# A change to a kernel

A Trainium2 kernel in Tile. Each change is traced through the code before it is run; then its result is given, and at the end why.

## The inputs

From the reference program:

~~~python
D_MODEL = 1024
BATCH = 1
SEQ = 512
DEPTH = 2
GRID_W = 64
CTX_LEN = 256
N_EVEN = (DEPTH + 1) // 2
N_ODD = DEPTH // 2
HEAD_DIM_A = 64
E_A = D_MODEL
HEADS_A = E_A // HEAD_DIM_A
E_B = D_MODEL
LORA_W = 64
LORA_A = 64
SHORT_CONV = 3
E_C = 2 * D_MODEL
CONF_CONV = 31
PROJ_EVEN = 4 * E_A + 4 * E_B
EVEN_SPLITS = [E_A, 2 * E_A, 3 * E_A, 4 * E_A, 4 * E_A + E_B, 4 * E_A + 2 * E_B, 4 * E_A + 3 * E_B]
RMS_EPS = 1e-6
LN_EPS = 1e-5
GN_EPS = 64e-5
kernel_name = "hybrid_rwkv7_shortconv_conformer_dit"
_drawn_inputs = setup_inputs
def setup_inputs(seed: int = 0) -> dict:
    key = jax.random.key(seed)
    ks = iter(jax.random.split(key, 40))
    nrm = lambda shape, s: jax.random.normal(next(ks), shape, jnp.float32) * s
    uni = lambda shape, lo, hi: jax.random.uniform(next(ks), shape, jnp.float32, lo, hi)
    D = D_MODEL
    return {
        "x": nrm((BATCH, SEQ, D), 1.0),
        "c": nrm((BATCH, D), 1.0),
        "ctx": nrm((BATCH, CTX_LEN, D), 1.0),
        "c_ctx": nrm((D,), 1.0),
        "mod_w": nrm((DEPTH, D, 3 * D), 0.5 * D ** -0.5),
        "mod_b": nrm((DEPTH, 3 * D), 0.01),
        "g_pre": 1.0 + nrm((DEPTH, D), 0.02),
        "g_post": 1.0 + nrm((DEPTH, D), 0.02),
        "ev_w_in": nrm((N_EVEN, D, PROJ_EVEN), D ** -0.5),
        "ev_w_out": nrm((N_EVEN, E_A + E_B, D), (E_A + E_B) ** -0.5),
        "ev_mu_rkv": uni((N_EVEN, 3, E_A), 0.0, 1.0),
        "ev_mu_wa": uni((N_EVEN, 2, D), 0.0, 1.0),
        "ev_w0": uni((N_EVEN, 2, E_A), -6.0, -0.5),
        "ev_w1": nrm((N_EVEN, 2, D, LORA_W), D ** -0.5),
        "ev_w2": nrm((N_EVEN, 2, LORA_W, E_A), 0.5 * LORA_W ** -0.5),
        "ev_a0": nrm((N_EVEN, 2, E_A), 0.1),
        "ev_a1": nrm((N_EVEN, 2, D, LORA_A), D ** -0.5),
        "ev_a2": nrm((N_EVEN, 2, LORA_A, E_A), 0.5 * LORA_A ** -0.5),
        "ev_k_k": 0.85 + nrm((N_EVEN, E_A), 0.05),
        "ev_k_a": 1.0 + nrm((N_EVEN, E_A), 0.05),
        "ev_r_k": nrm((N_EVEN, 2, HEADS_A, HEAD_DIM_A), 0.1),
        "ev_lnx_w": 1.0 + nrm((N_EVEN, E_A), 0.02),
        "ev_lnx_b": nrm((N_EVEN, E_A), 0.01),
        "ev_sc_w": nrm((N_EVEN, SHORT_CONV, E_B), SHORT_CONV ** -0.5),
        "od_w_in": nrm((N_ODD, D, 3 * E_C), D ** -0.5),
        "od_dw_w": nrm((N_ODD, CONF_CONV, E_C), CONF_CONV ** -0.5),
        "od_dw_b": nrm((N_ODD, E_C), 0.01),
        "od_ln_w": 1.0 + nrm((N_ODD, E_C), 0.02),
        "od_ln_b": nrm((N_ODD, E_C), 0.01),
        "od_w_out": nrm((N_ODD, E_C, D), E_C ** -0.5),
    }
def setup_inputs(seed=0):
    import zlib
    import numpy as np
    out = dict(_drawn_inputs(seed))
    spreads = {}
    factors = {'mod_b': 3.266,
     'g_pre': 3.867,
     'g_post': 6.965,
     'ev_mu_wa': 3.896,
     'ev_w1': 6.425,
     'ev_w2': 6.448,
     'ev_a0': 7.632,
     'ev_k_k': 22.088,
     'ev_k_a': 2.817,
     'ev_lnx_w': 200.0,
     'ev_lnx_b': 200.0,
     'od_dw_b': 8.0,
     'od_ln_w': 133.541,
     'od_ln_b': 200.0,
     'ctx': 3.237,
     'c_ctx': 7.036}
    for name, (base, spread) in spreads.items():
        noise = np.random.default_rng([zlib.crc32(name.encode()), seed]).standard_normal(out[name].shape)
        drawn = base * np.exp(spread * noise) if base else spread * noise
        out[name] = __import__('jax').numpy.asarray(drawn.astype(out[name].dtype))
    for name, factor in factors.items():
        out[name] = (out[name] * factor).astype(out[name].dtype)
    return out
~~~

## The kernel

This version passes the check below. Parts that the changes do not touch are left out, as marked.

~~~python
import math
from contextlib import ExitStack
import concourse.bass as bass
import concourse.tile as tile
from concourse import mybir
from concourse._compat import with_exitstack
F32 = mybir.dt.float32
F32R = mybir.dt.float32r
AF = mybir.ActivationFunctionType
ALU = mybir.AluOpType
PSUM = bass.MemoryType.PSUM
DRAM = bass.MemoryType.DRAM
P = 128
D = 1024
KT = 8
SEQ = 512
CTX = 256
TOK = CTX + SEQ
NPAIR = 8
CH = 64
NCTX = CTX // CH
NLAT = SEQ // CH
# ... lines 23 to 26 left out
KAPPA = math.exp(-0.5)
# ... lines 28 to 36 left out
def kernel_body(ctx: ExitStack, tc: tile.TileContext, I: dict, out: bass.AP):
    nc = tc.nc
    V, S, G, T = nc.vector, nc.scalar, nc.gpsimd, nc.tensor
    def mm(o, lhsT, rhs, start, stop):
        T.matmul(o, lhsT, rhs, start=start, stop=stop)
    def mm3(o, ah, al, bh, bl, start, stop):
        T.matmul(o, ah, bh, start=start, stop=False)
        T.matmul(o, ah, bl, start=False, stop=False)
        T.matmul(o, al, bh, start=False, stop=stop)
    cp = ctx.enter_context(tc.tile_pool(name="cp", bufs=1))
    dp = ctx.enter_context(tc.tile_pool(name="dp", bufs=1, space=DRAM))
    def const(name, shape, dt=F32):
# ... lines 49 to 55 stand in the diff
    epsr = const("epsr", [P, 3])
    G.memset(ones, 1.0)
    G.memset(epsr[:, 0:1], RMS_EPS)
    G.memset(epsr[:, 1:2], LN_EPS)
# ... lines 60 to 66 stand in the diff
        "g_pre0": I["g_pre"][0], "mod_b0": I["mod_b"][0], "c": I["c"][0], "c_ctx": I["c_ctx"],
        "mu_wa": I["ev_mu_wa"][0], "mu_rkv": I["ev_mu_rkv"][0], "w0": I["ev_w0"][0],
        "a0": I["ev_a0"][0], "k_k": I["ev_k_k"][0], "k_a": I["ev_k_a"][0], "r_k": I["ev_r_k"][0],
        "lnx_w": I["ev_lnx_w"][0], "lnx_b": I["ev_lnx_b"][0], "sc_w": I["ev_sc_w"][0],
        "mod_b1": I["mod_b"][1], "g_pre1": I["g_pre"][1], "g_post": I["g_post"],
        "ln_w": I["od_ln_w"][0], "ln_b": I["od_ln_b"][0],
# ... lines 73 to 78 left out
        for nm, n in grp:
            colpos[nm] = (gi, off, n)
            off += n
    def col(nm, j, n=1):
        gi, off, _ = colpos[nm]
        return colt[gi][:, off + j : off + j + n]
    s2 = const("s2", [P, KT, 2])
# ... lines 86 to 88 left out
    modc1 = const("modc1", [P, 24])
    gsc1 = const("gsc1", [P, 8])
    tanhT = const("tanhT", [P, TOK])
    xaT = const("xaT", [P, TOK])
    ysp = dp.tile([16, P, SEQ], F32, tag="ysp", name="ysp")
    w_in = I["ev_w_in"][0]
    with ExitStack() as l0:
        hpool = l0.enter_context(tc.tile_pool(name="hpool", bufs=1))
# ... lines 97 to 108 stand in the diff
            for j in range(2):
                nc.sync.dma_start(tokt[:, j, :], I["ctx"][0, j * P : (j + 1) * P, :])
            for j in range(4):
                nc.sync.dma_start(tokt[:, 2 + j, :], I["x"][0, j * P : (j + 1) * P, :])
            for gi, grp in enumerate((COLS_A, COLS_B, COLS_C)):
                rows = sp.tile([P, P], F32, tag=f"rows{gi}", name=f"rows{gi}")
                n_all = 0
                for nm, n in grp:
                    src = colsrc[nm]
                    while len(src.shape) > 1:
                        src = src.flatten() if False else src.rearrange(
                            "a b -> (a b)" if len(src.shape) == 2 else "a b c -> (a b c)")
                    nc.scalar.dma_start(rows[n_all : n_all + n, :], src.rearrange("(a b) -> a b", b=P))
                    n_all += n
                pt = ps_at(f"rowsT{gi}")
                T.transpose(pt[:, :n_all], rows[:n_all, :], ident[:n_all, :n_all])
# ... lines 125 to 136 stand in the diff
                                   in1=col("g_pre0", 0, 8).unsqueeze(2).to_broadcast([P, 8, 2]),
                                   op0=ALU.add, op1=ALU.mult)
            ss = sp.tile([P, 6], F32, tag="ss", name="ss")
            junk = sp.tile([P, D], F32, tag="junk", name="junk")
            for j in range(6):
                S.activation(junk, tokt[:, j, :], AF.Square, accum_out=ss[:, j : j + 1])
            rs = sp.tile([P, 6], F32, tag="rs", name="rs")
            S.activation(rs, ss, AF.Sqrt, bias=epsr[:, 0:1], scale=1.0 / D)
# ... lines 145 to 157 left out
            for z in range(2):
                nc.scalar.dma_start(w1c[:, :, z, :], I["ev_w1"][0, z].rearrange("(k p) r -> p k r", p=P))
                nc.scalar.dma_start(a1c[:, :, z, :], I["ev_a1"][0, z].rearrange("(k p) r -> p k r", p=P))
            pwl, pal = ps_mm("pwl"), ps_mm("pal")
            pwc = ps_at("pwc")
            for kt in range(KT):
                hp = sp2.tile([P, 772], F32, tag="hp", name=f"hp{kt}")
                for c0 in (0, 257, 771):
                    G.memset(hp[:, c0 : c0 + (2 if c0 == 257 else 1)], 0.0)
                for (z, o0, n, d0) in ((1, 0, CTX, 1), (0, CTX, SEQ, 259)):
# ... lines 168 to 176 stand in the diff
                for (zi, nm, w, pl) in ((0, "w", w1c, pwl), (1, "a", a1c, pal)):
                    xw = sp2.tile([P, 770], F32, tag="xw" + nm, name=f"xw{nm}{kt}")
                    V.scalar_tensor_tensor(out=xw, in0=dh, scalar=col("mu_wa", zi * 8 + kt), in1=hp[:, 1:771],
                                           op0=ALU.mult, op1=ALU.add)
                    lhs = w[:, kt].rearrange("p a b -> p (a b)")
                    mm(pl, lhs, xw[:, 258:770], kt == 0, kt == KT - 1)
                    mm(pwc[:, zi * CTX : (zi + 1) * CTX], lhs, xw[:, 0:CTX], kt == 0 and zi == 0, kt == KT - 1 and zi == 1)
            S.activation(tanhT[:, 0:CTX], pwc[:, 0:CTX], AF.Tanh)
# ... lines 185 to 308 stand in the diff
                    V.tensor_scalar(out=bon, in0=kd, scalar1=col("r_k", p), scalar2=None, op0=ALU.mult)
                elif lat:
# ... lines 311 to 338 stand in the diff
                        pav = pa[:, : 4 * wdt].rearrange("p (c x) -> p c x", x=wdt)
# ... lines 340 to 365 stand in the diff
            G.memset(X.rearrange("p s t -> p (s t)")[:, 0:1024:33], 1.0)
            for i in range(30, 0, -1):
                m = 31 - i
                tv = tmp[:, : i * m].rearrange("p (a b) -> p a b", b=m)
# ... lines 370 to 530 stand in the diff
            return lp.tile(shape, dt, tag=name, name=name)
        gg = big("gg", [P, 2, D])
        h1h = big("h1h", [P, KT, SEQ], F32R)
        h1l = big("h1l", [P, KT, SEQ], F32R)
        x1d = dp.tile([4, P, D], F32, tag="x1d", name="x1d")
        def w2k(name, dt=F32R):
            return lp.tile([P, 512], dt, tag="w2k", name=name, bufs=40)
        def split(src, name):
            raw = lp.tile([P, 512], F32, tag="raw", name=name + "r", bufs=6)
            dst = raw if len(src.shape) == 2 else raw.rearrange("p (k c) -> p k c", c=src.shape[2])
# ... lines 541 to 545 left out
        with ExitStack() as mo:
            mps = mo.enter_context(tc.tile_pool(name="mps", bufs=1, space=PSUM))
            mp1 = mps.tile([P, 32], F32, tag="mp1", name="mp1")
            for kt in range(KT):
                for q in range(4):
                    mw = lp.tile([P, D], F32, tag="xr", name=f"mw1_{kt}{q}", bufs=8)
                    src = I["mod_w"][0, :, 2048:3072] if q == 0 else I["mod_w"][1, :, (q - 1) * D : q * D]
# ... lines 553 to 563 left out
            for j in range(4):
                pg = mps.tile([P, 512], F32, tag="pg", name=f"pgb{j}", bufs=2)
# ... lines 566 to 606 left out
        cps = l1.enter_context(tc.tile_pool(name="cps", bufs=1, space=PSUM))
# ... lines 608 to 697 left out
        for j in range(16):
# ... lines 699 to 701 left out
            for half in range(2):
                wh, wl = split(src[:, 4 * half : 4 * half + 4, :], f"wz{j}{half}")
                for k in range(4):
                    kt = 4 * half + k
# ... lines 706 to 715 left out
        for mp_ in range(2):
            acc = [[pm_(f"f{mp_}{i}{n}") for n in range(2)] for i in range(2)]
            for j in range(16):
                yh, yl = ys[j]
                for n in range(2):
                    wh, wl = split(w2[j * P : (j + 1) * P, n * 512 : n * 512 + 512], f"wf{mp_}{j}{n}")
# ... lines 722 to 730 left out
def _consts():
    import numpy as np
    f = np.float32
    ident = np.eye(P, dtype=f)
    blk = np.zeros((P, P), f)
# ... lines 736 to 740 left out
    for half in range(2):
# ... lines 742 to 748 left out
    scm = np.ones((P, NLAT * 66), f)
# ... lines 750 to 764 left out
        fwd[r + 1], ker[r + 1] = xr, gi - gr
        fwd[r + 2], ker[r + 2] = xi, gr + gi
        inv[:, r] = yr + yi
        inv[:, r + 1] = yi
        inv[:, r + 2] = -yr
# ... lines 770 to 776 stand in the diff
        "ev_mu_wa", "ev_w0", "ev_w1", "ev_w2", "ev_a0", "ev_a1", "ev_a2", "ev_k_k", "ev_k_a", "ev_r_k",
        "ev_lnx_w", "ev_lnx_b", "ev_sc_w", "od_w_in", "od_dw_w", "od_dw_b", "od_ln_w", "od_ln_b", "od_w_out"]
def kernel(**inputs):
    import numpy as _np
    import concourse.bacc as _bacc
# ... lines 782 to 797 left out
~~~

## The check

Each version is built for the chip and then run in the instruction-level simulator with its race detector on. The run must end, and the outputs must be finite and agree with the reference within bounds. A version can fail by a data race, a semaphore race, a deadlock, NaN or inf, wrong values, a read of memory that it has not written, or a refusal by the build. The simulator fills memory that was never written with NaN and refuses most reads of bytes that still belong to an earlier tile. Tile gives a tile its slot at its first write; tiles of one tag take their slots in the order in which the code first writes them, while other ready work may be reordered; a deadlock over slots is found when the kernel is built. The race detector takes semaphore waits and drains, with what follows from them, as order. Queue order serves between TensorE's matmuls and transposes, except in the row-tile case below; on another engine it does not order a compute instruction's write after an earlier compute instruction's read, whatever the distance. It also counts as data races, when nothing orders them, two engines on one PSUM bank and 32-partition quadrant, reads included; two matmuls from different row tiles of one tiling mode into one bank and quadrant; and two Pool instructions in which different Q7 cores both read or both write the same 16 partitions, the cores being counted from each operand's start partition. A wait on an engine's compute instruction covers its earlier compute instructions. Most reads of SBUF or PSUM bytes last written under another tensor's name are refused, padding included.

## Change 1, to the kernel above

~~~diff
--- before.py
+++ after.py
@@ -49,7 +49,7 @@
         return cp.tile(shape, dt, tag=name, name=name)
     ident = const("ident", [P, P])
     blk = const("blk", [P, P])
-    blkm = const("blkm", [P, P])
+    ctr = const("ctr", [P, P])
     maskE = const("maskE", [P, 2, P])
     scm = const("scm", [P, NLAT * 66])
     ones = const("ones", [P, P])
@@ -60,7 +60,7 @@
     G.memset(epsr[:, 2:3], GN_EPS)
     nc.sync.dma_start(ident, I["ident"])
     nc.scalar.dma_start(blk, I["blk"])
-    nc.scalar.dma_start(blkm, I["blkm"])
+    nc.scalar.dma_start(ctr, I["ctr"])
     nc.scalar.dma_start(maskE, I["maskE"])
     nc.scalar.dma_start(scm, I["scm"])
     colsrc = {
@@ -97,12 +97,12 @@
         wp = l0.enter_context(tc.tile_pool(name="wp", bufs=2))
         ps = l0.enter_context(tc.tile_pool(name="ps", bufs=1, space=PSUM))
         def ps_mm(name):
-            return ps.tile([P, 512], F32, tag="mm", name=name, bufs=3)
+            return ps.tile([P, 512], F32, tag="mm", name=name, bufs=2)
         def ps_at(name):
             return ps.tile([P, 512], F32, tag="at", name=name, bufs=2)
-        hh = hpool.tile([P, KT, TOK], F32R, tag="hh", name="hh")
-        hl = hpool.tile([P, KT, TOK], F32R, tag="hl", name="hl")
-        with ExitStack() as st:
+        hlat = tuple(hpool.tile([P, KT, SEQ], F32R, tag=t, name=t) for t in ("hlh", "hll"))
+        def start(hch, hcl):
+            st = ExitStack()
             sp = st.enter_context(tc.tile_pool(name="sp", bufs=1))
             sp2 = st.enter_context(tc.tile_pool(name="sp2", bufs=2))
             tokt = sp.tile([P, 6, D], F32, tag="tokt", name="tokt")
@@ -125,12 +125,14 @@
                 V.tensor_copy(colt[gi], pt[:, :n_all])
             S.activation(s2[:, :, 0], col("c", 0, 8), AF.Silu)
             S.activation(s2[:, :, 1], col("c_ctx", 0, 8), AF.Silu)
-            mp = ps.tile([P, 16, 2], F32, tag="uh", name="mp")
+            mp = ps.tile([P, 16, 2], F32, tag="uh0", name="mp")
             for kt in range(KT):
-                mw = sp2.tile([P, 2048], F32, tag="mw", name=f"mw{kt}", bufs=3)
-                nc.gpsimd.dma_start(mw, I["mod_w"][0, kt * P : (kt + 1) * P, 0:2048])
-                for j in range(16):
-                    mm(mp[:, j, :], mw[:, j * P : (j + 1) * P], s2[:, kt, :], kt == 0 and j == 0, kt == KT - 1 and j == 15)
+                for q in range(2):
+                    mw = sp2.tile([P, D], F32, tag="mw", name=f"mw{kt}{q}", bufs=5)
+                    nc.gpsimd.dma_start(mw, I["mod_w"][0, kt * P : (kt + 1) * P, q * D : (q + 1) * D])
+                    for j in range(8):
+                        mm(mp[:, 8 * q + j, :], mw[:, j * P : (j + 1) * P], s2[:, kt, :],
+                           kt == 0 and q == 0 and j == 0, kt == KT - 1 and q == 1 and j == 7)
             V.tensor_tensor(out=modc0, in0=mp, in1=col("mod_b0", 0, 16).unsqueeze(2).to_broadcast([P, 16, 2]),
                             op=ALU.add)
             V.scalar_tensor_tensor(out=gsc0, in0=modc0[:, 8:16, :], scalar=1.0,
@@ -168,9 +170,9 @@
                     V.tensor_scalar(out=hp[:, d0 : d0 + n], in0=xT[:, kt, o0 : o0 + n],
                                     scalar1=gsc0[:, kt, z : z + 1], scalar2=modc0[:, kt, z : z + 1],
                                     op0=ALU.mult, op1=ALU.add)
-                    S.copy(hh[:, kt, o0 : o0 + n], hp[:, d0 : d0 + n])
-                    V.tensor_tensor(out=hl[:, kt, o0 : o0 + n], in0=hp[:, d0 : d0 + n], in1=hh[:, kt, o0 : o0 + n],
-                                    op=ALU.subtract)
+                    dh_, dl_ = (hch, hcl) if z else hlat
+                    S.copy(dh_[:, kt, :], hp[:, d0 : d0 + n])
+                    V.tensor_tensor(out=dl_[:, kt, :], in0=hp[:, d0 : d0 + n], in1=dh_[:, kt, :], op=ALU.subtract)
                 dh = sp2.tile([P, 770], F32, tag="dh", name=f"dh{kt}")
                 G.tensor_tensor(out=dh, in0=hp[:, 0:770], in1=hp[:, 2:772], op=ALU.add)
                 V.scalar_tensor_tensor(out=dh, in0=dh, scalar=0.5, in1=hp[:, 1:771], op0=ALU.mult, op1=ALU.subtract)
@@ -185,124 +187,129 @@
             S.activation(tanhT[:, CTX:], pwl, AF.Tanh)
             S.copy(xaT[:, 0:CTX], pwc[:, CTX : 2 * CTX])
             S.copy(xaT[:, CTX:], pal)
-        wk = l0.enter_context(tc.tile_pool(name="wk", bufs=1))
-        def persist(name, shape):
-            return wk.tile(shape, F32, tag=name, name=name)
-        raw = persist("raw", [P, SEQ + 2])
-        cx = persist("cx", [P, NLAT, 66])
-        sg = persist("sg", [P, NLAT, 66])
-        Nt = persist("Nt", [P, 32, 32])
-        TT = persist("TT", [P, 32, 64])
-        H0 = persist("H0", [P, NPAIR, 2, P])
-        omu = persist("omu", [P, 24])
-        hmu = persist("hmu", [P, 24])
-        oka = persist("oka", [P, 8])
-        G.memset(raw[:, 0:1], 0.0)
+            st.close()
+        cvp = l0.enter_context(tc.tile_pool(name="cvp", bufs=1))
+        cx = cvp.tile([P, NLAT, 66], F32, tag="cx", name="cx")
+        H0 = cvp.tile([P, NPAIR, 2, P], F32, tag="H0", name="H0")
+        omu = cvp.tile([P, 24], F32, tag="omu", name="omu")
+        hmu = cvp.tile([P, 24], F32, tag="hmu", name="hmu")
+        hka = cvp.tile([P, 8], F32, tag="hka", name="hka")
+        oka = cvp.tile([P, 8], F32, tag="oka", name="oka")
+        hcol = cvp.tile([P, 80], F32, tag="hcol", name="hcol")
         G.memset(cx[:, :, 0:66:65], 0.0)
-        G.memset(sg[:, :, 0:66:65], 0.0)
-        G.memset(Nt, 0.0)
-        G.memset(TT, 0.0)
-        uh = ps.tile([P, 512], F32, tag="uh", name="uh", bufs=1)
-        V.memset(uh, 0.0)
+        uhs = [ps.tile([P, 512], F32, tag=f"uh{i}", name=f"uh{i}") for i in range(2)]
+        for u in uhs:
+            V.memset(u, 0.0)
         V.tensor_scalar(out=omu, in0=col("mu_rkv", 0, 24), scalar1=-1.0, scalar2=1.0, op0=ALU.mult, op1=ALU.add)
         V.tensor_scalar(out=hmu, in0=col("mu_rkv", 0, 24), scalar1=0.5, scalar2=None, op0=ALU.mult)
-        V.tensor_scalar(out=oka, in0=col("k_a", 0, 8), scalar1=-1.0, scalar2=1.0, op0=ALU.mult, op1=ALU.add)
+        V.tensor_scalar(out=hka, in0=col("k_a", 0, 8), scalar1=0.5, scalar2=None, op0=ALU.mult)
+        V.tensor_scalar(out=oka, in0=hka, scalar1=-1.0, scalar2=1.0, op0=ALU.mult, op1=ALU.add)
+        half = {}
+        ho = 0
+        for nmh, nh in (("w0", 16), ("a0", 16), ("lnx_w", 8), ("lnx_b", 8), ("sc_w", 24)):
+            V.tensor_scalar(out=hcol[:, ho : ho + nh], in0=col(nmh, 0, nh), scalar1=0.5, scalar2=None, op0=ALU.mult)
+            half[nmh] = ho
+            ho += nh
+        def hc(nmh, j):
+            return hcol[:, half[nmh] + j : half[nmh] + j + 1]
+        env = {}
         def load_w(cb, name):
-            wr = wp.tile([P, KT, P], F32, tag="wr", name="wr" + name, bufs=2)
-            nc.sync.dma_start(wr, w_in[:, cb * P : (cb + 1) * P].rearrange("(k p) c -> p k c", p=P))
-            wh = wp.tile([P, KT, P], F32R, tag="wh", name="wh" + name)
-            wl = wp.tile([P, KT, P], F32R, tag="wl", name="wl" + name)
-            S.copy(wh, wr)
-            V.tensor_tensor(out=wl, in0=wr, in1=wh, op=ALU.subtract)
-            return wh, wl
-        def proj(w, o, t0, n):
+            hv = []
+            for b in range(2):
+                wr = wp.tile([P, 4, P], F32, tag="wr", name=f"wr{name}{b}", bufs=4)
+                nc.sync.dma_start(wr, w_in[b * 512 : b * 512 + 512, cb * P : (cb + 1) * P].rearrange(
+                    "(k p) c -> p k c", p=P))
+                wh = wp.tile([P, 4, P], F32R, tag="wh", name=f"wh{name}{b}", bufs=3)
+                wl = wp.tile([P, 4, P], F32R, tag="wl", name=f"wl{name}{b}", bufs=3)
+                S.copy(wh, wr)
+                V.tensor_tensor(out=wl, in0=wr, in1=wh, op=ALU.subtract)
+                hv.append((wh, wl))
+            return hv
+        def proj(w, o, h, n):
             for kt in range(KT):
-                mm3(o, w[0][:, kt, :], w[1][:, kt, :], hh[:, kt, t0 : t0 + n], hl[:, kt, t0 : t0 + n],
-                    kt == 0, kt == KT - 1)
-        def tl(tag, name, n=SEQ, bufs=1):
-            return wk.tile([P, SEQ], F32, tag=tag, name=name, bufs=bufs)[:, :n]
+                wh, wl = w[kt // 4]
+                mm3(o, wh[:, kt % 4, :], wl[:, kt % 4, :], h[0][:, kt, :], h[1][:, kt, :], kt == 0, kt == KT - 1)
         def ch3(t):
             return t.rearrange("p (c x) -> p c x", x=CH)
-        def shifted(p, which, nm, t0, n):
+        def tl(tag, name, n, bufs=1):
+            return env["wk"].tile([P, env["n"]], F32, tag=tag, name=name, bufs=bufs)[:, :n]
+        def shifted(p, which, nm, n):
             w = load_w(which * 8 + p, nm)
             pl = ps_mm("p" + nm)[:, :n]
-            proj(w, pl, t0, n)
+            proj(w, pl, env["h"], n)
             j = which * 8 + p
             res = tl("rkv"[which] + "_", nm, n)
-            sh = tl("tmp", "sh" + nm, n, 4)
+            sh = tl("tmp", "sh" + nm, n, 3)
+            raw = env["raw"]
             S.copy(raw[:, 1 : n + 1], pl)
-            G.memset(raw[:, n + 1 : n + 2], 0.0)
             S.activation(res, pl, AF.Copy, scale=omu[:, j : j + 1])
             G.tensor_tensor(out=sh, in0=raw[:, 0:n], in1=raw[:, 2 : n + 2], op=ALU.add)
             V.scalar_tensor_tensor(out=res, in0=sh, scalar=hmu[:, j : j + 1], in1=res, op0=ALU.mult, op1=ALU.add)
             return res
-        def rnorm(src, n, floor, bias, name):
-            c = tl("tmp", "rnc" + name, n, 4)
-            V.transpose(c, src)
-            nb = n // 32
-            q = wk.tile([P, SEQ // 32], F32, tag="rnq", name="rnq" + name, bufs=2)
-            cv = c.rearrange("p (a b) -> p a b", b=32)[:, :, 0]
-            if bias is None:
-                S.activation(q[:, :nb], cv, AF.Sqrt)
-                V.tensor_scalar(out=q[:, :nb], in0=q[:, :nb], scalar1=floor, scalar2=None, op0=ALU.max)
-            else:
-                S.activation(q[:, :nb], cv, AF.Sqrt, bias=bias)
-            V.reciprocal(q[:, :nb], q[:, :nb])
-            r = tl("tmp", "rr" + name, n, 4)
-            V.transpose(r.rearrange("p (a b) -> p a b", b=32), q[:, :nb].unsqueeze(2).to_broadcast([P, nb, 32]))
-            return r
-        def prep(p, lat):
-            st = {"lat": lat}
+        def prep(p, lat, q0):
+            wk = env["wk"]
             t0, n, nch = (CTX, SEQ, NLAT) if lat else (0, CTX, NCTX)
             nm = ("l" if lat else "c") + str(p)
             wdt = P if lat else CH
+            nq = 2 * nch
+            st = {"lat": lat, "nm": nm, "p": p, "nch": nch, "q0": q0}
             lw = wk.tile([P, 2, P], F32, tag="lw", name="lw" + nm, bufs=2)
             for z in range(2):
                 nc.scalar.dma_start(lw[64 * z : 64 * z + 64, 0, :], I["ev_w2"][0, z, :, p * P : (p + 1) * P])
                 nc.scalar.dma_start(lw[64 * z : 64 * z + 64, 1, :], I["ev_a2"][0, z, :, p * P : (p + 1) * P])
-            k_ = shifted(p, 1, "k" + nm, t0, n)
-            v_ = shifted(p, 2, "v" + nm, t0, n)
-            r_ = shifted(p, 0, "r" + nm, t0, n) if lat else None
-            sq = tl("tmp", "sq" + nm, n, 4)
+            k_ = shifted(p, 1, "k" + nm, n)
+            v_ = shifted(p, 2, "v" + nm, n)
+            r_ = shifted(p, 0, "r" + nm, n) if lat else None
+            sq = tl("tmp", "sq" + nm, n, 3)
             S.activation(sq, k_, AF.Square, scale=col("k_k", p))
             pl = ps_at("ss" + nm)[:, :n]
             mm(pl, blk, sq, True, True)
-            rk = rnorm(pl, n, 1e-12, None, "k" + nm)
+            ct = tl("tmp", "rnc" + nm, n, 3)
+            V.transpose(ct, pl)
+            nb = n // 32
+            rq = wk.tile([P, nb], F32, tag="rnq", name="rnq" + nm, bufs=2)
+            S.activation(rq, ct.rearrange("p (a b) -> p a b", b=32)[:, :, 0], AF.Sqrt)
+            V.tensor_scalar(out=rq, in0=rq, scalar1=1e-12, scalar2=None, op0=ALU.max)
+            V.reciprocal(rq, rq)
+            rk = tl("tmp", "rr" + nm, n, 3)
+            V.transpose(rk.rearrange("p (a b) -> p a b", b=32), rq.unsqueeze(2).to_broadcast([P, nb, 32]))
             kk = tl("kk", "kk" + nm, n)
             V.scalar_tensor_tensor(out=kk, in0=k_, scalar=col("k_k", p), in1=rk, op0=ALU.mult, op1=ALU.mult)
-            UV = wk.tile([P, NLAT, P], F32, tag="UV", name="UV" + nm)
+            UV = wk.tile([P, nch, P], F32, tag="UV", name="UV" + nm, bufs=env["nb"])
             for g in range(nch // 4):
                 pv = ps_at(f"pv{nm}{g}")
                 for c in range(4):
-                    mm(pv[64:128, c * P : (c + 1) * P], v_[:, (4 * g + c) * CH : (4 * g + c + 1) * CH], ident, True, True)
+                    mm(pv[64:128, c * P : (c + 1) * P], v_[:, (4 * g + c) * CH : (4 * g + c + 1) * CH], ctr, True, True)
                 S.copy(UV[64:128, 4 * g : 4 * g + 4, :], pv[64:128].rearrange("p (c x) -> p c x", x=P))
-            st["UV"] = UV
-            st["PC"], st["AR"], st["BKt"], st["E"] = [], [], [], {}
-            st["N12"] = wk.tile([P, 2 * NLAT, 32], F32, tag="N12", name="N12" + nm)
+            E = wk.tile([P, 2, nq, wdt], F32, tag="E", name="E" + nm, bufs=env["nb"])
+            st["UV"], st["E"] = UV, E
+            st["PC"], st["AR"], st["BKt"] = [], [], []
             if lat:
-                bon = tl("bon", "bon" + nm)
+                bon = tl("bon", "bon" + nm, n, 2)
             for z in range(2):
                 rows = slice(64 * z, 64 * z + 64)
                 ts = slice(t0, t0 + n)
+                sg = env["sg"]
                 pl = ps_at(f"lw{nm}{z}")[:, :n]
                 mm(pl, lw[rows, 0, :], tanhT[rows, ts], True, True)
-                S.activation(sg[:, :nch, 1:65], ch3(pl), AF.Sigmoid, bias=col("w0", z * 8 + p))
+                S.activation(sg[:, :, 1:65], ch3(pl), AF.Tanh, bias=hc("w0", z * 8 + p), scale=0.5)
+                V.tensor_scalar(out=sg[:, :, 1:65], in0=sg[:, :, 1:65], scalar1=1.0, scalar2=None, op0=ALU.add)
                 pl = ps_at(f"la{nm}{z}")[:, :n]
                 mm(pl, lw[rows, 1, :], xaT[rows, ts], True, True)
-                a = tl(f"a{z}", f"a{nm}{z}", n)
-                S.activation(a, pl, AF.Sigmoid, bias=col("a0", z * 8 + p))
-                cum = wk.tile([P, NLAT, 66], F32, tag="P", name=f"P{nm}{z}")[:, :nch, :]
+                a = tl("a", f"a{nm}{z}", n, 1)
+                S.activation(a, pl, AF.Tanh, bias=hc("a0", z * 8 + p), scale=0.5)
+                cum = wk.tile([P, nch, 66], F32, tag="P", name=f"P{nm}{z}")
                 cumf = cum.rearrange("p c x -> p (c x)")
-                sgf = sg[:, :nch, :].rearrange("p c x -> p (c x)")
+                sgf = sg.rearrange("p c x -> p (c x)")
                 V.tensor_tensor_scan(cumf, scm[:, : nch * 66], sgf if z == 0 else sgf[:, ::-1], 0.0, ALU.mult, ALU.add)
-                iP = ch3(tl("tmp", f"iP{nm}{z}", n, 4))
-                S.activation(iP, cum[:, :, 1:65], AF.Exp, scale=KAPPA)
-                S.activation(cum, cum, AF.Exp, scale=-KAPPA)
-                PC = wk.tile([P, NLAT], F32, tag=f"PC{z}", name=f"PC{nm}{z}", bufs=2)
-                G.tensor_copy(PC[:, :nch], cum[:, :, 64])
+                iP = ch3(tl("tmp", f"iP{nm}{z}", n, 3))
+                S.activation(iP, cum[:, :, 1:65], AF.Exp, scale=0.5 * KAPPA)
+                S.activation(cum, cum, AF.Exp, scale=-0.5 * KAPPA)
+                PC = wk.tile([P, nch], F32, tag=f"PC{z}", name=f"PC{nm}{z}", bufs=2 * env["nb"])
+                G.tensor_copy(PC, cum[:, :, 64])
                 st["PC"].append(PC)
                 kd = tl("kd", f"kd{nm}{z}", n)
-                V.tensor_scalar(out=kd, in0=a, scalar1=col("k_a", p), scalar2=oka[:, p : p + 1],
+                V.tensor_scalar(out=kd, in0=a, scalar1=hka[:, p : p + 1], scalar2=oka[:, p : p + 1],
                                 op0=ALU.mult, op1=ALU.add)
                 V.tensor_tensor(out=kd, in0=kd, in1=k_, op=ALU.mult)
                 if lat and z == 0:
@@ -311,28 +318,25 @@
                     V.scalar_tensor_tensor(out=bon, in0=kd, scalar=col("r_k", 8 + p), in1=bon,
                                            op0=ALU.mult, op1=ALU.add)
                     V.tensor_tensor(out=bon, in0=bon, in1=r_, op=ALU.mult)
-                V.tensor_tensor(out=a, in0=a, in1=kk, op=ALU.mult)
-                AR = wk.tile([P, NLAT, P], F32, tag=f"AR{z}", name=f"AR{nm}{z}")
-                BK = wk.tile([P, NLAT, P], F32, tag="BK", name=f"BK{nm}{z}")
-                kka, ba, kdc = ch3(kk), ch3(a), ch3(kd)
-                Pr = cum
-                iPr = iP
+                V.scalar_tensor_tensor(out=a, in0=a, scalar=1.0, in1=kk, op0=ALU.add, op1=ALU.mult)
+                AR = wk.tile([P, nch, wdt], F32, tag="AR", name=f"AR{nm}{z}", bufs=3 if lat else 8)
+                BK = wk.tile([P, nch, P], F32, tag="BK", name=f"BK{nm}{z}")
+                kka, ba, kdc, Pr, iPr = ch3(kk), ch3(a), ch3(kd), cum, iP
                 if z:
                     Pr, iPr = Pr[:, ::-1, :], iP[:, ::-1, :]
                     kka, ba = kka[:, :, ::-1], ba[:, :, ::-1]
-                V.scalar_tensor_tensor(out=AR[:, :nch, 0:CH], in0=kka, scalar=-1.0, in1=Pr[:, :, 0:CH],
+                V.scalar_tensor_tensor(out=AR[:, :, 0:CH], in0=kka, scalar=-1.0, in1=Pr[:, :, 0:CH],
                                        op0=ALU.mult, op1=ALU.mult)
                 if lat:
                     Pi = Pr[:, :, 1:65]
                     V.tensor_tensor(out=AR[:, :, CH:], in0=ch3(r_), in1=Pi[:, :, ::-1] if z else Pi, op=ALU.mult)
-                V.tensor_tensor(out=BK[:, :nch, 0:CH], in0=ba, in1=iPr, op=ALU.mult)
-                V.tensor_tensor(out=BK[:, :nch, CH:], in0=kdc, in1=iPr[:, :, ::-1] if z else iPr, op=ALU.mult)
+                V.scalar_tensor_tensor(out=BK[:, :, 0:CH], in0=ba, scalar=0.5, in1=iPr, op0=ALU.mult, op1=ALU.mult)
+                V.tensor_tensor(out=BK[:, :, CH:], in0=kdc, in1=iPr[:, :, ::-1] if z else iPr, op=ALU.mult)
                 st["AR"].append(AR)
-                BKt = wk.tile([P, NLAT, P], F32, tag=f"BKt{z}", name=f"BKt{nm}{z}")
+                BKt = wk.tile([P, nch, P], F32, tag="BKt", name=f"BKt{nm}{z}", bufs=3 if lat else 8)
                 st["BKt"].append(BKt)
                 for g in range(nch // 4):
-                    E = wk.tile([P, 2, 4, P], F32, tag=f"E{z}{g}", name=f"E{nm}{z}{g}")
-                    st["E"][z, g] = E
+                    u0 = z * nch + 4 * g
                     for h in range(2):
                         hs = slice(64 * h, 64 * h + 64)
                         pa = ps_at(f"pa{nm}{z}{g}{h}")
@@ -340,26 +344,27 @@
                         for c in range(4):
                             cc = 4 * g + c
                             mm(pav[:, c, :], BK[hs, cc, :], AR[hs, cc, 0:wdt], True, True)
-                        V.tensor_tensor(out=E[:, h, :, 0:wdt], in0=pav,
+                        V.tensor_tensor(out=E[:, h, u0 : u0 + 4, :], in0=pav,
                                         in1=maskE[:, z : z + 1, 0:wdt].to_broadcast([P, 4, wdt]), op=ALU.mult)
-                        q0 = z * nch + 4 * g
-                        for b in range(2):
-                            S.copy(Nt[64 * h + 32 * b : 64 * h + 32 * b + 32, q0 : q0 + 4, :],
-                                   E[32 * b : 32 * b + 32, h, :, 32 * b : 32 * b + 32])
-                        G.tensor_copy(st["N12"][64 * h : 64 * h + 32, q0 : q0 + 4, :], E[0:32, h, :, 32:64])
                 for g in range(nch // 4):
                     pb = ps_at(f"pb{nm}{z}{g}")
                     for c in range(4):
                         T.transpose(pb[:, c * P : (c + 1) * P], BK[:, 4 * g + c, :], ident)
                     S.copy(BKt[:, 4 * g : 4 * g + 4, :], pb.rearrange("p (c x) -> p c x", x=P))
+            Nt = env["Nt"]
+            for h in range(2):
+                for b in range(2):
+                    bs = slice(32 * b, 32 * b + 32)
+                    S.copy(Nt[64 * h + 32 * b : 64 * h + 32 * b + 32, q0 : q0 + nq, :], E[bs, h, :, bs])
             if lat:
                 pb = ps_at("pbon" + nm)
                 mm(pb, blk, bon, True, True)
-                V.tensor_tensor(out=bon, in0=pb, in1=v_, op=ALU.mult)
+                V.scalar_tensor_tensor(out=bon, in0=pb, scalar=0.5, in1=v_, op0=ALU.mult, op1=ALU.mult)
                 st["bv"] = bon
-            solve(nm, nch, st)
             return st
-        def solve(nm, nch, st):
+        def solve(sts):
+            wk, Nt = env["wk"], env["Nt"]
+            nm = sts[0]["nm"]
             X = wk.tile([P, 32, 32], F32, tag="X", name="X" + nm)
             V.transpose(X.rearrange("p s t -> p t s"), Nt.rearrange("p q t -> p t q"))
             tmp = wk.tile([P, 256], F32, tag="xtmp", name="xtmp" + nm)
@@ -370,161 +375,195 @@
                 G.tensor_tensor(out=tv, in0=X[:, :i, i : i + 1].to_broadcast([P, i, m]),
                                 in1=X[:, i : i + 1, i + 1 :].to_broadcast([P, i, m]), op=ALU.mult)
                 G.tensor_tensor(out=X[:, :i, i + 1 :], in0=X[:, :i, i + 1 :], in1=tv, op=ALU.add)
-            V.transpose(TT[:, :, 32:64].rearrange("p q t -> p t q"), X.rearrange("p s t -> p t s"))
-            V.transpose(Nt.rearrange("p q s -> p s q"), X)
-            N12 = st["N12"]
-            nq = 2 * nch
-            for h in range(2):
-                r1 = slice(64 * h, 64 * h + 32)
-                V.tensor_copy(TT[r1, 0:nq, 0:32], TT[r1, 0:nq, 32:64])
-            pg = ps_at("pg" + nm)
-            for h in range(2):
-                r1, r2 = slice(64 * h, 64 * h + 32), slice(64 * h + 32, 64 * h + 64)
-                for q in range(nq):
-                    mm(pg[r2, q * 32 : q * 32 + 32], N12[r1, q, :], Nt[r1, q, :], True, True)
-                S.copy(N12[r2, 0:nq, :], pg[r2, : nq * 32].rearrange("p (c x) -> p c x", x=32))
-            px = ps_at("px" + nm)
-            for h in range(2):
-                r1, r2 = slice(64 * h, 64 * h + 32), slice(64 * h + 32, 64 * h + 64)
-                for q in range(nq):
-                    mm(px[r1, q * 32 : q * 32 + 32], N12[r2, q, :], TT[r2, q, 32:64], True, True)
-                S.copy(TT[r1, 0:nq, 32:64], px[r1, : nq * 32].rearrange("p (c x) -> p c x", x=32))
-            V.tensor_copy(TT[0:64, 16 : 16 + nq, :], TT[64:128, 0:nq, :])
+            R1 = Nt
+            R2 = wk.tile([P, 32, 32], F32, tag="R2", name="R2" + nm)
+            V.transpose(R1.rearrange("p q t -> p t q"), X.rearrange("p s t -> p t s"))
+            V.transpose(R2.rearrange("p q s -> p s q"), X)
+            for st in sts:
+                E, nch, q0, nmp = st["E"], st["nch"], st["q0"], st["nm"]
+                nq = 2 * nch
+                N12 = wk.tile([P, nq, 32], F32, tag="N12", name="N12" + nmp)
+                Gs = N12
+                G.tensor_copy(N12[64:96], E[0:32, 1, :, 32:64])
+                for h in range(2):
+                    for b in range(2):
+                        src = R1[64 * h + 32 * b : 64 * h + 32 * b + 32, q0 : q0 + nq, :]
+                        bs = slice(32 * b, 32 * b + 32)
+                        V.tensor_copy(E[bs, h, :, bs], src)
+                pg = ps_at("pg" + nmp)
+                px = ps_at("px" + nmp)
+                for h in range(2):
+                    r1, r2 = slice(64 * h, 64 * h + 32), slice(64 * h + 32, 64 * h + 64)
+                    for q in range(nq):
+                        lh = N12[64:96, q, :] if h else E[0:32, 0, q, 32:64]
+                        mm(pg[r2, q * 32 : q * 32 + 32], lh, R2[r1, q0 + q, :], True, True)
+                    S.copy(Gs[r2], pg[r2, : nq * 32].rearrange("p (c x) -> p c x", x=32))
+                for h in range(2):
+                    r1, r2 = slice(64 * h, 64 * h + 32), slice(64 * h + 32, 64 * h + 64)
+                    for q in range(nq):
+                        mm(px[r1, q * 32 : q * 32 + 32], Gs[r2, q, :], R1[r2, q0 + q, :], True, True)
+                    S.copy(E[0:32, h, :, 32:64], px[r1, : nq * 32].rearrange("p (c x) -> p c x", x=32))
         def two(t, ca, cb):
             lo, hi = min(ca, cb), max(ca, cb)
             return t[:, lo : hi + 1 : hi - lo, :]
-        def chain(p, st):
-            lat = st["lat"]
-            nch = NLAT if lat else NCTX
-            nm = ("l" if lat else "c") + str(p)
+        def scale_H(st, H, i):
+            t = env["wk"].tile([P, 2, P], F32, tag="HP", name=f"HP{st['nm']}_{i}", bufs=env["nh"])
+            for z in range(2):
+                V.tensor_scalar(out=t[:, z, :], in0=H[:, z, :], scalar1=st["PC"][z][:, i : i + 1], scalar2=None,
+                                op0=ALU.mult)
+            return t
+        def chain_step(st, i):
+            wk = env["wk"]
+            lat, nch, nm, p = st["lat"], st["nch"], st["nm"], st["p"]
             UV, E, BKt, AR, PC = st["UV"], st["E"], st["BKt"], st["AR"], st["PC"]
             W = P if lat else CH
-            if lat:
-                Osb = wk.tile([P, NLAT, P], F32, tag="Osb", name=f"Osb{p}")
-            def scale_H(H, i):
-                t = wk.tile([P, 2, P], F32, tag="HP", name=f"HP{nm}_{i}", bufs=2)
-                for z in range(2):
-                    G.tensor_scalar(out=t[:, z, :], in0=H[:, z, :], scalar1=PC[z][:, i : i + 1], scalar2=None,
-                                    op0=ALU.mult)
-                return t
-            H = H0[:, p] if lat else None
-            HP = scale_H(H, 0) if lat else None
-            for i in range(nch):
-                cs = (i, nch - 1 - i)
-                zo = ps.tile([P, 2, P], F32, tag="zo", name=f"zo{nm}_{i}", bufs=2)
+            uh = uhs[p % 2]
+            if i == 0:
+                st["H"] = H0[:, p] if lat else None
+                st["HP"] = scale_H(st, st["H"], 0) if lat else None
+                if lat:
+                    st["O"] = wk.tile([P, NLAT, P], F32, tag="Osb", name=f"Osb{p}")
+            H, HP = st["H"], st["HP"]
+            cs = (i, nch - 1 - i)
+            zo = ps.tile([P, 2, P], F32, tag="zo", name=f"zo{nm}_{i}", bufs=2)
+            for z in range(2):
+                c = cs[z]
+                if H is not None:
+                    mm(zo[0:W, z, :], AR[z][:, c, 0:W], H[:, z, :], z == 0, False)
+                for h in range(2):
+                    mm(zo[0:64, z, 64 * h : 64 * h + 64], E[64:128, h, z * nch + c, 0:CH],
+                       UV[64:128, c, 64 * h : 64 * h + 64], H is None and z == 0 and h == 0, z == 1 and h == 1)
+            Zs = wk.tile([64, 2, P], F32, tag="Zs", name=f"Zs{nm}_{i}", bufs=2)
+            V.tensor_copy(Zs, zo[0:64])
+            for z in range(2):
+                for h in range(2):
+                    mm(uh[0:64, z * P + 64 * h : z * P + 64 * h + 64], E[0:64, h, z * nch + cs[z], 0:CH],
+                       Zs[:, z, 64 * h : 64 * h + 64], True, True)
+            uv = uh[0:64, 0:256].rearrange("p (z x) -> p z x", x=P)
+            if cs[1] < cs[0]:
+                uv = uv[:, ::-1, :]
+            S.copy(two(UV[0:64], *cs), uv)
+            if not lat or i < nch - 1:
                 for z in range(2):
                     c = cs[z]
-                    if H is not None:
-                        mm(zo[0:W, z, :], AR[z][:, c, 0:W], H[:, z, :], z == 0, False)
                     for h in range(2):
-                        mm(zo[0:64, z, 64 * h : 64 * h + 64], E[z, c // 4][64:128, h, c % 4, 0:CH],
-                           UV[64:128, c, 64 * h : 64 * h + 64], H is None and z == 0 and h == 0, z == 1 and h == 1)
-                Zs = wk.tile([64, 2, P], F32, tag="Zs", name=f"Zs{nm}_{i}", bufs=2)
-                V.tensor_copy(Zs, zo[0:64])
+                        hs = slice(64 * h, 64 * h + 64)
+                        o = 256 + z * P + 64 * h
+                        mm(uh[hs, o : o + 64], BKt[z][:, c, hs], UV[:, c, hs], True, True)
+                if not lat and i == nch - 1:
+                    Hn = H0[:, p]
+                else:
+                    Hn = wk.tile([P, 2, P], F32, tag="H", name=f"H{nm}_{i}", bufs=env["nh"])
                 for z in range(2):
-                    q = z * nch + cs[z]
+                    pc = PC[z][:, i : i + 1]
+                    src = uh[:, 256 + z * P : 256 + (z + 1) * P]
+                    if H is None:
+                        V.tensor_scalar(out=Hn[:, z, :], in0=src, scalar1=pc, scalar2=None, op0=ALU.mult)
+                    else:
+                        V.scalar_tensor_tensor(out=Hn[:, z, :], in0=src, scalar=pc, in1=HP[:, z, :],
+                                               op0=ALU.mult, op1=ALU.add)
+                st["H"] = Hn
+                if i < nch - (2 if lat else 1):
+                    st["HP"] = scale_H(st, Hn, i + 1)
+            if lat:
+                for z in range(2):
+                    c = cs[z]
                     for h in range(2):
-                        mm(uh[0:64, z * P + 64 * h : z * P + 64 * h + 64], TT[0:64, 16 * h + q, :],
-                           Zs[:, z, 64 * h : 64 * h + 64], True, True)
-                uv = uh[0:64, 0:256].rearrange("p (z x) -> p z x", x=P)
+                        hs = slice(64 * h, 64 * h + 64)
+                        mm(zo[64:128, z, hs], E[:, h, z * nch + c, CH:], UV[:, c, hs], False, z == 1 and h == 1)
+                src = zo[64:128]
                 if cs[1] < cs[0]:
-                    uv = uv[:, ::-1, :]
-                S.copy(two(UV[0:64], *cs), uv)
-                if not lat or i < nch - 1:
-                    for z in range(2):
-                        c = cs[z]
-                        for h in range(2):
-                            hs = slice(64 * h, 64 * h + 64)
-                            o = 256 + z * P + 64 * h
-                            mm(uh[hs, o : o + 64], BKt[z][:, c, hs], UV[:, c, hs], True, True)
-                    if not lat and i == nch - 1:
-                        Hn = H0[:, p]
-                    else:
-                        Hn = wk.tile([P, 2, P], F32, tag="H", name=f"H{nm}_{i}", bufs=2)
-                    for z in range(2):
-                        pc = PC[z][:, i : i + 1]
-                        src = uh[:, 256 + z * P : 256 + (z + 1) * P]
-                        if H is None:
-                            V.tensor_scalar(out=Hn[:, z, :], in0=src, scalar1=pc, scalar2=None, op0=ALU.mult)
-                        else:
-                            V.scalar_tensor_tensor(out=Hn[:, z, :], in0=src, scalar=pc, in1=HP[:, z, :],
-                                                   op0=ALU.mult, op1=ALU.add)
-                    H = Hn
-                    if i < nch - (2 if lat else 1):
-                        HP = scale_H(H, i + 1)
-                if lat:
-                    for z in range(2):
-                        c = cs[z]
-                        for h in range(2):
-                            hs = slice(64 * h, 64 * h + 64)
-                            mm(zo[64:128, z, hs], E[z, c // 4][:, h, c % 4, CH:], UV[:, c, hs], False, z == 1 and h == 1)
-                    src = zo[64:128]
-                    if cs[1] < cs[0]:
-                        src = src[:, ::-1, :]
-                    dst = two(Osb[64:128], *cs)
-                    if i < nch // 2:
-                        V.tensor_copy(dst, src)
-                    else:
-                        V.tensor_tensor(out=dst, in0=src, in1=dst, op=ALU.add)
-            if lat:
-                finish(p, st, Osb)
+                    src = src[:, ::-1, :]
+                dst = two(st["O"][64:128], *cs)
+                if i < nch // 2:
+                    S.copy(dst, src)
+                else:
+                    V.tensor_tensor(out=dst, in0=src, in1=dst, op=ALU.add)
         def gate(p, cb, nm):
             w = load_w(cb + p, f"{nm}{p}")
             pz = ps_mm(f"p{nm}{p}")
-            proj(w, pz, CTX, SEQ)
-            g = tl("gz" + nm, f"g{nm}{p}")
-            S.activation(g, pz, AF.Sigmoid)
-            V.tensor_tensor(out=g, in0=pz, in1=g, op=ALU.mult)
+            proj(w, pz, hlat, SEQ)
+            g = cvp.tile([P, SEQ], F32, tag="gz", name=f"g{nm}{p}", bufs=2)
+            S.activation(g, pz, AF.Tanh, scale=0.5)
+            V.scalar_tensor_tensor(out=g, in0=g, scalar=1.0, in1=pz, op0=ALU.add, op1=ALU.mult)
             return g
-        def finish(p, st, Osb):
-            gz = gate(p, 24, "za")
+        def finish(st):
+            wk, p, Osb = env["wk"], st["p"], st["O"]
+            O3 = Osb[64:128].rearrange("p c (h x) -> p (c h) x", x=CH)
+            sq = wk.tile([P, NLAT * 2, CH], F32, tag="X", name=f"osq{p}")
+            S.activation(sq[64:128], O3, AF.Square)
+            rq = wk.tile([P, 16], F32, tag="orq", name=f"orq{p}")
+            V.tensor_reduce(rq[64:128], sq[64:128], mybir.AxisListType.X, ALU.add)
+            S.activation(rq[64:128], rq[64:128], AF.Sqrt, bias=epsr[64:128, 2:3], scale=1.0 / CH)
+            V.reciprocal(rq[64:128], rq[64:128])
+            V.tensor_tensor(out=O3, in0=O3, in1=rq[64:128].unsqueeze(2).to_broadcast([64, 16, CH]), op=ALU.mult)
             po = ps_at(f"po{p}")
             for c in range(NLAT):
                 T.transpose(po[:, c * CH : (c + 1) * CH], Osb[64:128, c, :], ident[64:128, 64:128])
-            oT = tl("oT", f"oT{p}")
-            S.copy(oT, po)
-            pm = ps_at(f"pm{p}")
-            mm(pm, blkm, oT, True, True)
-            V.tensor_tensor(out=oT, in0=oT, in1=pm, op=ALU.subtract)
-            sq = tl("tmp", f"osq{p}", SEQ, 4)
-            S.activation(sq, oT, AF.Square)
-            pv = ps_at(f"pvar{p}")
-            mm(pv, blkm, sq, True, True)
-            rs = rnorm(pv, SEQ, None, epsr[:, 2:3], f"o{p}")
-            V.tensor_tensor(out=oT, in0=oT, in1=rs, op=ALU.mult)
-            V.scalar_tensor_tensor(out=oT, in0=oT, scalar=col("lnx_w", p), in1=st["bv"], op0=ALU.mult, op1=ALU.add)
-            V.scalar_tensor_tensor(out=oT, in0=oT, scalar=col("lnx_b", p), in1=gz, op0=ALU.add, op1=ALU.mult)
+            gz = gate(p, 24, "za")
+            oT = tl("tmp", f"oT{p}", SEQ, 3)
+            V.scalar_tensor_tensor(out=oT, in0=po, scalar=hc("lnx_w", p), in1=st["bv"], op0=ALU.mult, op1=ALU.add)
+            V.scalar_tensor_tensor(out=oT, in0=oT, scalar=hc("lnx_b", p), in1=gz, op0=ALU.add, op1=ALU.mult)
             nc.sync.dma_start(ysp[p], oT)
         def conv_branch(p):
             w = load_w(40 + p, f"cg{p}")
             pcg = ps_mm(f"pcg{p}")
-            proj(w, pcg, CTX, SEQ)
-            cg = tl("cg", f"cg{p}")
+            proj(w, pcg, hlat, SEQ)
+            cg = cvp.tile([P, SEQ], F32, tag="cg", name=f"cg{p}")
             S.copy(cg, pcg)
             w = load_w(48 + p, f"xb{p}")
             pxb = ps_mm(f"pxb{p}")
-            proj(w, pxb, CTX, SEQ)
+            proj(w, pxb, hlat, SEQ)
             V.tensor_tensor(out=cx[:, :, 1:65], in0=ch3(pxb), in1=ch3(cg), op=ALU.mult)
-            yb = tl("yb", f"yb{p}")
-            V.tensor_scalar(out=ch3(yb), in0=cx[:, :, 0:64], scalar1=col("sc_w", p), scalar2=None, op0=ALU.mult)
+            yb = cvp.tile([P, SEQ], F32, tag="yb", name=f"yb{p}")
+            V.tensor_scalar(out=ch3(yb), in0=cx[:, :, 0:64], scalar1=hc("sc_w", p), scalar2=None, op0=ALU.mult)
             for j in (1, 2):
-                V.scalar_tensor_tensor(out=ch3(yb), in0=cx[:, :, j : j + 64], scalar=col("sc_w", 8 * j + p),
+                V.scalar_tensor_tensor(out=ch3(yb), in0=cx[:, :, j : j + 64], scalar=hc("sc_w", 8 * j + p),
                                        in1=ch3(yb), op0=ALU.mult, op1=ALU.add)
             w = load_w(32 + p, f"bg{p}")
             pbg = ps_mm(f"pbg{p}")
-            proj(w, pbg, CTX, SEQ)
+            proj(w, pbg, hlat, SEQ)
             V.tensor_tensor(out=yb, in0=pbg, in1=yb, op=ALU.mult)
             gz = gate(p, 56, "zb")
             G.tensor_tensor(out=yb, in0=yb, in1=gz, op=ALU.mult)
             nc.sync.dma_start(ysp[8 + p], yb)
-        work = [(p, False) for p in range(NPAIR)] + [(p, True) for p in range(NPAIR)]
-        st = prep(*work[0])
-        for i, (p, lat) in enumerate(work):
-            chain(p, st)
-            if i + 1 < len(work):
-                st = prep(*work[i + 1])
-            if i >= NPAIR:
-                conv_branch(p)
+        def phase(pool, lat):
+            n, nch = (SEQ, NLAT) if lat else (CTX, NCTX)
+            env.update(wk=pool, n=n, h=hlat if lat else (hch, hcl), nb=2 if lat else 4, nh=2 if lat else 8)
+            for nm, shape in (("raw", [P, n + 2]), ("sg", [P, nch, 66]), ("Nt", [P, 32, 32])):
+                env[nm] = pool.tile(shape, F32, tag=nm, name=nm + str(lat))
+            G.memset(env["raw"][:, 0 : n + 2 : n + 1], 0.0)
+            G.memset(env["sg"][:, :, 0:66:65], 0.0)
+            if lat:
+                G.memset(env["Nt"], 0.0)
+        with ExitStack() as pc_:
+            pch = pc_.enter_context(tc.tile_pool(name="pch", bufs=1))
+            hch = pch.tile([P, KT, CTX], F32R, tag="hch", name="hch")
+            hcl = pch.tile([P, KT, CTX], F32R, tag="hcl", name="hcl")
+            start(hch, hcl)
+            pcx = pc_.enter_context(tc.tile_pool(name="pcx", bufs=1))
+            phase(pcx, False)
+            for b in range(2):
+                sts = [prep(4 * b + j, False, 8 * j) for j in range(4)]
+                solve(sts)
+                for i in range(NCTX):
+                    for st in sts:
+                        chain_step(st, i)
+                for j in range(4):
+                    conv_branch(4 * b + j)
+        with ExitStack() as pl_:
+            plt = pl_.enter_context(tc.tile_pool(name="plt", bufs=1))
+            phase(plt, True)
+            sts = [prep(0, True, 0)]
+            solve(sts[0:1])
+            for p in range(NPAIR):
+                if p + 1 < NPAIR:
+                    sts.append(prep(p + 1, True, 0))
+                for i in range(NLAT):
+                    chain_step(sts[p], i)
+                if p + 1 < NPAIR:
+                    solve(sts[p + 1 : p + 2])
+                finish(sts[p])
     with ExitStack() as l1:
         lp = l1.enter_context(tc.tile_pool(name="lp", bufs=1))
         def big(name, shape, dt=F32):
@@ -770,7 +809,7 @@
     inv[:, NPROD - 1] = 1
     dbe = np.zeros((NPROD, 1))
     dbe[NPROD - 1] = 1
-    return {"ident": ident, "blk": blk, "blkm": blk / f(64), "maskE": m, "scm": scm,
+    return {"ident": ident, "blk": blk, "ctr": ident - blk / f(64), "maskE": m, "scm": scm,
             "dfw": np.concatenate([fwd.T, fwd.T], 0).astype(f), "dft": ker.T.astype(f).copy(),
             "dbe": dbe.astype(f), "dinv": inv.T.astype(f).copy()}
 _INS = ["x", "c", "ctx", "c_ctx", "mod_w", "mod_b", "g_pre", "g_post", "ev_w_in", "ev_w_out", "ev_mu_rkv",
~~~

### Trace

1. Hunks, in order.
 - Constants: `blkm` becomes `ctr` (tile, DMA, and host array `ident - blk / f(64)`).
 - PSUM: tag `mm` goes from 3 to 2 buffers. `uh` splits into `uh0` and `uh1`, and `mp` moves to tag `uh0`.
 - `hh`/`hl` split into `hlat` [P,8,512] and `hch`/`hcl` [P,8,256].
 - The block `with ExitStack() as st:` becomes `def start(hch, hcl):`, closed by `st.close()`.
 - `mw` is halved to [P,1024], 5 buffers, with 16 loads.
 - Pool `wk` is replaced by `cvp` and one pool per phase in `env`. `hka` and `hcol` hold halved columns, and `oka` is 1 - `hka`.
 - Sigmoids become tanh. `load_w` works in half blocks. `solve` takes a list and uses `R1`, `R2`, `N12`, and E in place.
 - `chain` becomes `chain_step`. `finish` normalises before transposing. A new driver runs context pairs in fours and latent pairs with a lookahead.

2. PSUM space: `mm` 2, `at` 2, `uh0` 1, `uh1` 1, `zo` 2, so 8 banks of 2 KiB. This fits exactly. The Trainium skill states 8 banks per partition.

3. `mw`: kt=0, q=0, j=0 starts and kt=7, q=1, j=7 stops. The indices `8 * q + j` run 0 to 15, as before. One start clears the bank, and later columns overwrite and then accumulate. Correct.

4. Algebra of the halves.
 - With a = (1+th)/2, 1 - k_a + k_a·a = (1 - hka) + hka·th, which is `oka` plus `hka` times tanh.
 - BK's first half takes 0.5·(th+1)·kk.
 - The decay has sg = 2σ with scale `0.5 * KAPPA`.
 - The gate gives 2·silu, offset by the halved `lnx_w`, `lnx_b`, `sc_w` and by 0.5 in `bv`.
 All agree.

5. `ctr` centres v over its head. The recurrence is linear in each value channel, with coefficients independent of v. O is therefore already centred, and mean square plus GN_EPS is the variance plus GN_EPS. The bonus still uses the uncentred `v_`. Correct.

6. `solve`: for h=0 the left operand is `E[0:32, 0, q, 32:64]` against `R2[0:32]`. For h=1 it is `N12[64:96]` against `R2[64:96]`. The outputs fall in quadrants 1 and 3, then 0 and 2, so different row tiles do not share a quadrant. E's lower-left block would be zero only by the mask, whose making is left out. The context quartet fills q 0–31 (4 × 8). Latent q 16–31 is memset, and later keeps unit diagonals that `X` rewrites with 1.0 anyway. No fault here.

7. Lookahead slots: AR has three buffers in the latent phase. prep(0) takes two, prep(1) z=0 the third, and z=1 waits for chain 0's last read. Does chain 0 need anything behind that wait? It uses `zo`, `uh`, `Zs`, `H`, `HP` and `Osb`, none held by prep(1). Other ready work may be reordered, so that wait ends.

8. Now the place of the call. `def start(hch, hcl):` only defines a function. Its body runs at `start(hch, hcl)` inside `with ExitStack() as pc_:`, near the end. The lines after `st.close()` at outer indentation are issued first: the `cvp` tiles, then
 `uhs = [ps.tile([P, 512], F32, tag=f"uh{i}", ...)]`, `V.memset(u, 0.0)`,
 `V.tensor_scalar(out=omu, in0=col("mu_rkv", 0, 24), ...)`.
 In the old code all of these followed the `with` body. Does anything now read what `start` has yet to write?

9. `col` returns slices of `colt`, and the printed writer is `V.tensor_copy(colt[gi], pt[:, :n_all])`, inside `start`. The reads for `omu`, `hmu`, `hka` and `hcol` come earlier in code order. Thus the columns are read before any write to them, and the later write becomes a write after read. That is a fault on every schedule, whether as an unallocated tile or as NaN bytes.

10. The second question is the shared tag. `uh0` has the pool's `bufs=1`. First trip: `uhs[0]` is first written by `V.memset(u, 0.0)` and takes the only slot. Later `start` creates `mp = ps.tile([P, 16, 2], F32, tag="uh0", ...)`, whose first write is the matmul at kt=0, q=0, j=0. That write needs `uhs[0]` released.

11. When is `uhs[0]` released? After all its accessors, and `uh = uhs[p % 2]` in `chain_step` uses it for p = 0, 2, 4, 6 in both phases. The last is latent pair 6. Those steps need UV, E and AR, which need `hch` or, in the latent phase, `hlat` through `proj`. `hch`, like the first tile of `hlat`, is `S.copy(dh_[:, kt, :], hp[...])`, and `hp` needs `gsc0` and `modc0`. `modc0` is `V.tensor_tensor(out=modc0, in0=mp, ...)`, which needs `mp`.

12. So `mp` waits for `uhs[0]`'s release, and `uhs[0]`'s accessors wait for `mp`. Reordering does not help: tiles of one tag are first written in code order, and the memset precedes `mp`. In the old code `mp` came first, then `uh`, both on tag `uh`, so the slot passed on. The new call position reverses them.

13. Remaining places, briefly. `hcol` holds 16+16+8+8+24 = 72 of 80 columns. `raw` pads are at 0 and n+1 through `0 : n + 2 : n + 1`. The Pool copy to `N12[64:96]` always uses the same two cores, so these copies do not collide with one another. Square, reduce and reciprocal in `finish` stay on partitions 64–127. No further fault.

14. Weighing: two faults follow from `start` being called late. The early column read would show in the simulator, or stop the builder if it rejects a tile with no slot. The cycle over the single `uh0` slot is certain on every schedule and is found while the kernel is built, before simulation. The forecast is a deadlock over slots, with the read of unwritten columns as the next likeliest report.

Verdict before the run: it deadlocks (chance of passing: 3 in 100).

### Result

The version deadlocked.

~~~text
DeadlockException: Deadlock detected!
Tile mw21_225 (needed by I-226, InstDMACopy from kernel.py::132) is waiting for a slot of tag 'mw' of pool 'sp2' (bufs=5); all of that tag's slots are held by mw00_175, mw01_185, mw10_195, mw11_205, mw20_215.
Tile hp2_486 (needed by I-487, InstMemset from kernel.py::168) is waiting for a slot of tag 'hp' of pool 'sp2' (bufs=2); all of that tag's slots are held by hp0_444, hp1_465.
Tile mp_174 (needed by I-177, InstMatmult from kernel.py::41) is waiting for a slot of tag 'uh0' of pool 'ps' (bufs=1); all of that tag's slots are held by uh0_110.
Tile whvc01_682 (needed by I-684, InstTensorCopy from kernel.py::224) is waiting for a slot of tag 'wh' of pool 'wp' (bufs=3); all of that tag's slots are held by whkc00_633, whkc01_639, whvc00_676.
Tile wrvc11_883 (needed by I-884, InstDMACopy from kernel.py::220) is waiting for a slot of tag 'wr' of pool 'wp' (bufs=4); all of that tag's slots are held by wrkc10_834, wrkc11_840, wrvc01_680, wrvc10_877.
If the tiles on a line above must be live at the same time, raise bufs= for their tag or give some of them another tag.
  line 833, in kernel: with _tile.TileContext(nc) as tc:
~~~

## Trying a fix

Steps 10 to 12 found this: `mp_174` at I-177 waits for the single `uh0` slot that `uh0_110` holds. The `mw`, `hp`, `wh` and `wr` lines queue behind it. Step 9's early `col` reads share the late `start` call, so the repair must move both below it.

~~~diff
--- before.py
+++ after.py
@@ -198,17 +198,4 @@
         hcol = cvp.tile([P, 80], F32, tag="hcol", name="hcol")
         G.memset(cx[:, :, 0:66:65], 0.0)
-        uhs = [ps.tile([P, 512], F32, tag=f"uh{i}", name=f"uh{i}") for i in range(2)]
-        for u in uhs:
-            V.memset(u, 0.0)
-        V.tensor_scalar(out=omu, in0=col("mu_rkv", 0, 24), scalar1=-1.0, scalar2=1.0, op0=ALU.mult, op1=ALU.add)
-        V.tensor_scalar(out=hmu, in0=col("mu_rkv", 0, 24), scalar1=0.5, scalar2=None, op0=ALU.mult)
-        V.tensor_scalar(out=hka, in0=col("k_a", 0, 8), scalar1=0.5, scalar2=None, op0=ALU.mult)
-        V.tensor_scalar(out=oka, in0=hka, scalar1=-1.0, scalar2=1.0, op0=ALU.mult, op1=ALU.add)
-        half = {}
-        ho = 0
-        for nmh, nh in (("w0", 16), ("a0", 16), ("lnx_w", 8), ("lnx_b", 8), ("sc_w", 24)):
-            V.tensor_scalar(out=hcol[:, ho : ho + nh], in0=col(nmh, 0, nh), scalar1=0.5, scalar2=None, op0=ALU.mult)
-            half[nmh] = ho
-            ho += nh
         def hc(nmh, j):
             return hcol[:, half[nmh] + j : half[nmh] + j + 1]
@@ -542,4 +529,17 @@
             hcl = pch.tile([P, KT, CTX], F32R, tag="hcl", name="hcl")
             start(hch, hcl)
+            uhs = [ps.tile([P, 512], F32, tag=f"uh{i}", name=f"uh{i}") for i in range(2)]
+            for u in uhs:
+                V.memset(u, 0.0)
+            V.tensor_scalar(out=omu, in0=col("mu_rkv", 0, 24), scalar1=-1.0, scalar2=1.0, op0=ALU.mult, op1=ALU.add)
+            V.tensor_scalar(out=hmu, in0=col("mu_rkv", 0, 24), scalar1=0.5, scalar2=None, op0=ALU.mult)
+            V.tensor_scalar(out=hka, in0=col("k_a", 0, 8), scalar1=0.5, scalar2=None, op0=ALU.mult)
+            V.tensor_scalar(out=oka, in0=hka, scalar1=-1.0, scalar2=1.0, op0=ALU.mult, op1=ALU.add)
+            half = {}
+            ho = 0
+            for nmh, nh in (("w0", 16), ("a0", 16), ("lnx_w", 8), ("lnx_b", 8), ("sc_w", 24)):
+                V.tensor_scalar(out=hcol[:, ho : ho + nh], in0=col(nmh, 0, nh), scalar1=0.5, scalar2=None, op0=ALU.mult)
+                half[nmh] = ho
+                ho += nh
             pcx = pc_.enter_context(tc.tile_pool(name="pcx", bufs=1))
             phase(pcx, False)
~~~

`mp` now takes `uh0` first and frees it once `modc0` is computed; only then does the memset of `uhs[0]` need the slot. The columns are read after `colt` is written. Every pool opens and closes where it did, so the SBUF and PSUM totals stay as they were, and the functions find `uhs` and `half` when called. The remaining risk is a second fault that the deadlock hid, in values or in a slot cycle later on. Chance of passing: 85 in 100.

The patched version passed the check.

The run confirms that the patched version builds and agrees with the reference; it was not run on a chip. The patch cures the slot cycle and gives up no part of the change. The moved `col` reads were not tested alone, so their share is not proven. The cause's "the repair must move both below it" is too strong: the reads must follow the writes of `colt` inside `start`, but putting `mp` on another of the existing PSUM tags could also break the cycle. The lines that make `colt` are left out, so the fault of the early reads rests on its one printed writer.

## Why change 1 failed

The deciding rule is stated under the check: Tile gives a tile its slot at its first write, and tiles of one tag are first written in the code's order. In the passing kernel `mp` was written before `uh` on one tag, so the slot passed on, and the `with` body had filled `colt` before the `col(...)` reads below it.

On a chip. The build stops while the instructions are being ordered, so no program exists and nothing reaches a chip.

The trace in hindsight. Steps 10 to 12 decided it, and the message confirms them. Step 9's second fault, the `col(...)` reads ahead of `start`, was not reported by the failing run; the patched version does not have it, since those reads now follow `start(hch, hcl)`. Step 9 left open how that fault would show, and no run settles it. Step 7's claim that the AR lookahead wait ends is borne out: the patched version kept those lines and built. Step 6 rested on a left-out line for the mask; the patched version gave right values with it.

To carry over. When a block of setup becomes a function called later, list each tag and each constant it shares with the lines that now run before it. A tile must not have to wait for a slot of its tag while every slot is held by tiles whose remaining uses depend on that tile.
